# A change to a kernel

A Trainium2 kernel in Tile. Each change is traced through the code before it is run; then its result is given, and at the end why.

## The reference

~~~python
import jax, jax.numpy as jnp
from jax import lax
import numpy as np
D_MODEL = 1024
BATCH = 1
SEQ = 1024
DEPTH = 2
SB_HEADS = 8
SB_HEAD_DIM = 64
SB_WIDTH = SB_HEADS * SB_HEAD_DIM
MLA_HEADS = 8
MLA_NOPE_DIM = 64
MLA_ROPE_DIM = 32
MLA_V_DIM = 64
MLA_QK_DIM = MLA_NOPE_DIM + MLA_ROPE_DIM
MLA_Q_RANK = 384
MLA_KV_RANK = 256
MLA_WIDTH = MLA_HEADS * MLA_V_DIM
D_FF = 4 * D_MODEL
BLOCK_Q = 128
ROPE_THETA = 10000.0
NORM_EPS = 1e-6
N_MOD = 6
IN_WIDTHS = (SB_WIDTH, SB_WIDTH, SB_WIDTH, MLA_Q_RANK, MLA_KV_RANK, MLA_ROPE_DIM, D_MODEL, D_MODEL)
IN_DIM = sum(IN_WIDTHS)
kernel_name = "hybrid_stickbreaking_mla_sqrelu_adaln"
def _rms_norm(x, g):
    xf = x.astype(jnp.float32)
    y = xf * lax.rsqrt(jnp.mean(xf * xf, axis=-1, keepdims=True) + NORM_EPS)
    return y.astype(x.dtype) * g
def _split_cols(p, widths):
    outs, start = [], 0
    for w in widths:
        outs.append(p[..., start:start + w])
        start += w
    return outs
def _rope_tables(positions):
    inv_freq = 1.0 / (ROPE_THETA ** (jnp.arange(0, MLA_ROPE_DIM, 2, dtype=jnp.float32) / MLA_ROPE_DIM))
    ang = positions.astype(jnp.float32)[..., None] * inv_freq
    return jnp.cos(ang), jnp.sin(ang)
def _apply_rope(t, cos, sin):
    half = t.shape[-1] // 2
    t1, t2 = t[..., :half], t[..., half:]
    cs = cos[:, :, None, :].astype(t.dtype)
    sn = sin[:, :, None, :].astype(t.dtype)
    return jnp.concatenate([t1 * cs - t2 * sn, t2 * cs + t1 * sn], axis=-1)
def _stick_breaking_weights(z, mask):
    log_fail = jnp.where(mask, jax.nn.log_sigmoid(-z), 0.0)
    later = lax.cumsum(log_fail, axis=3, reverse=True) - log_fail
    return jnp.where(mask, jnp.exp(jax.nn.log_sigmoid(z) + later), 0.0)
def _softmax_weights(z, mask):
    return jax.nn.softmax(jnp.where(mask, z, -jnp.inf), axis=-1)
def _causal_block_attention(q, k, v, weight_fn, strict):
    seq = q.shape[1]
    scale = q.shape[-1] ** -0.5
    outs = []
    for t0 in range(0, seq, BLOCK_Q):
        end = t0 + BLOCK_Q
        z = jnp.einsum('bqhd,bkhd->bhqk', q[:, t0:end].astype(jnp.float32),
                       k[:, :end].astype(jnp.float32)) * scale
        t_idx = t0 + jnp.arange(BLOCK_Q)[:, None]
        s_idx = jnp.arange(end)[None, :]
        mask = (s_idx < t_idx) if strict else (s_idx <= t_idx)
        w = weight_fn(z, mask)
        outs.append(jnp.einsum('bhqk,bkhd->bqhd', w.astype(v.dtype), v[:, :end]))
    return jnp.concatenate(outs, axis=1)
def setup_inputs(seed: int = 0) -> dict:
    key = jax.random.key(seed)
    ks = jax.random.split(key, 20)
    def nrm(k, shape, fan_in):
        return jax.random.normal(k, shape, jnp.float32) * (fan_in ** -0.5)
    def gain(k, shape):
        return 1.0 + 0.05 * jax.random.normal(k, shape, jnp.float32)
    x = jax.random.normal(ks[0], (BATCH, SEQ, D_MODEL), jnp.float32)
    c = jax.random.normal(ks[1], (BATCH, D_MODEL), jnp.float32)
    offsets = jax.random.randint(ks[2], (BATCH, 1), 0, 1024, dtype=jnp.int32)
    positions = (offsets + jnp.arange(SEQ, dtype=jnp.int32)[None, :]).astype(jnp.int32)
    return {
        "x": x,
        "c": c,
        "positions": positions,
        "w_ada": nrm(ks[3], (DEPTH, D_MODEL, N_MOD * D_MODEL), D_MODEL),
        "b_ada": 0.02 * jax.random.normal(ks[4], (DEPTH, N_MOD * D_MODEL), jnp.float32),
        "g_mix_norm": gain(ks[5], (DEPTH, D_MODEL)),
        "w_in": nrm(ks[6], (DEPTH, D_MODEL, IN_DIM), D_MODEL),
        "g_q_lat": gain(ks[7], (DEPTH, MLA_Q_RANK)),
        "w_q_up": nrm(ks[8], (DEPTH, MLA_Q_RANK, MLA_HEADS * MLA_QK_DIM), MLA_Q_RANK),
        "g_kv_lat": gain(ks[9], (DEPTH, MLA_KV_RANK)),
        "w_kv_up": nrm(ks[10], (DEPTH, MLA_KV_RANK, MLA_HEADS * (MLA_NOPE_DIM + MLA_V_DIM)), MLA_KV_RANK),
        "w_sb_out": nrm(ks[11], (DEPTH, SB_WIDTH, D_MODEL), SB_WIDTH),
        "w_mla_out": nrm(ks[12], (DEPTH, MLA_WIDTH, D_MODEL), MLA_WIDTH),
        "w_mix_out": nrm(ks[13], (DEPTH, D_MODEL, D_MODEL), D_MODEL),
        "g_mlp_norm": gain(ks[14], (DEPTH, D_MODEL)),
        "w_up": nrm(ks[15], (DEPTH, D_MODEL, D_FF), D_MODEL),
        "w_down": nrm(ks[16], (DEPTH, D_FF, D_MODEL), D_FF),
        "g_final": gain(ks[17], (D_MODEL,)),
    }
def reference(x, c, positions, w_ada, b_ada, g_mix_norm, w_in, g_q_lat, w_q_up,
              g_kv_lat, w_kv_up, w_sb_out, w_mla_out, w_mix_out, g_mlp_norm,
              w_up, w_down, g_final):
    B, S, _ = x.shape
    cos, sin = _rope_tables(positions)
    c_act = jax.nn.silu(c)
    for l in range(DEPTH):
        mod = (c_act @ w_ada[l] + b_ada[l])[:, None, :]
        shift1, scale1, gate1, shift2, scale2, gate2 = jnp.split(mod, N_MOD, axis=-1)
        h = _rms_norm(x, g_mix_norm[l]) * (1.0 + scale1) + shift1
        p = h @ w_in[l]
        q_sb, k_sb, v_sb, q_lat, kv_lat, k_rope, gate_sb, gate_mla = _split_cols(p, IN_WIDTHS)
        o_sb = _causal_block_attention(
            q_sb.reshape(B, S, SB_HEADS, SB_HEAD_DIM),
            k_sb.reshape(B, S, SB_HEADS, SB_HEAD_DIM),
            v_sb.reshape(B, S, SB_HEADS, SB_HEAD_DIM),
            _stick_breaking_weights, strict=True)
        o_sb = o_sb.reshape(B, S, SB_WIDTH) @ w_sb_out[l]
        q = (_rms_norm(q_lat, g_q_lat[l]) @ w_q_up[l]).reshape(B, S, MLA_HEADS, MLA_QK_DIM)
        kv = (_rms_norm(kv_lat, g_kv_lat[l]) @ w_kv_up[l]).reshape(
            B, S, MLA_HEADS, MLA_NOPE_DIM + MLA_V_DIM)
        k_nope, v_mla = kv[..., :MLA_NOPE_DIM], kv[..., MLA_NOPE_DIM:]
        q_full = jnp.concatenate(
            [q[..., :MLA_NOPE_DIM], _apply_rope(q[..., MLA_NOPE_DIM:], cos, sin)], axis=-1)
        k_pe = _apply_rope(k_rope[:, :, None, :], cos, sin)
        k_full = jnp.concatenate(
            [k_nope, jnp.broadcast_to(k_pe, (B, S, MLA_HEADS, MLA_ROPE_DIM))], axis=-1)
        o_mla = _causal_block_attention(q_full, k_full, v_mla, _softmax_weights, strict=False)
        o_mla = o_mla.reshape(B, S, MLA_WIDTH) @ w_mla_out[l]
        merged = jax.nn.sigmoid(gate_sb) * o_sb + jax.nn.sigmoid(gate_mla) * o_mla
        x = x + gate1 * (merged @ w_mix_out[l])
        h = _rms_norm(x, g_mlp_norm[l]) * (1.0 + scale2) + shift2
        x = x + gate2 * (jnp.square(jax.nn.relu(h @ w_up[l])) @ w_down[l])
    return _rms_norm(x, g_final)
_drawn_inputs = setup_inputs
def setup_inputs(seed=0):
    import zlib
    import numpy as np
    out = dict(_drawn_inputs(seed))
    spreads = {}
    factors = {'g_q_lat': 8.0, 'g_kv_lat': 5.706}
    for name, (base, spread) in spreads.items():
        noise = np.random.default_rng([zlib.crc32(name.encode()), seed]).standard_normal(out[name].shape)
        drawn = base * np.exp(spread * noise) if base else spread * noise
        out[name] = __import__('jax').numpy.asarray(drawn.astype(out[name].dtype))
    for name, factor in factors.items():
        out[name] = (out[name] * factor).astype(out[name].dtype)
    return out
~~~

## The kernel

This version passes the check below. Parts that the changes do not touch are left out, as marked.

~~~python
import heapq
from contextlib import ExitStack
import numpy as np
import concourse.bass as bass
import concourse.tile as tile
from concourse import mybir
from concourse._compat import with_exitstack
F32 = mybir.dt.float32
F32R = mybir.dt.float32r
BF16 = mybir.dt.bfloat16
I32 = mybir.dt.int32
AF = mybir.ActivationFunctionType
# ... lines 13 to 16 left out
P = 128
S = 1024
D = 1024
KT = D // P
HALF = 512
DEPTH = 2
H = 8
HD = 64
QK_DIM = 96
QR = 384
KVR = 256
DFF = 4096
EPS = 1e-6
NEG = -1e30
# ... lines 31 to 43 stand in the diff
def cols(view):
    return view.rearrange("(k p) c -> p k c", p=P)
class View:
    def __init__(self, tile, chain=(), dims=None, box=None):
        self.tile, self.chain = tile, chain
        if box is None:
            dims = [(i, 0, n) for i, n in enumerate(tile.shape)]
            box = [(0, n) for n in tile.shape]
        self.dims, self.box = dims, box
    @property
    def shape(self):
        assert self.dims is not None
        return [b - a for _, a, b in self.dims]
    def __getitem__(self, key):
        chain = self.chain + (("__getitem__", (key,), {}),)
        if self.dims is None:
            return View(self.tile, chain, None, self.box)
        key = key if isinstance(key, tuple) else (key,)
        dims, box = [], list(self.box)
        for i, (d, a, b) in enumerate(self.dims):
# ... lines 64 to 67 left out
            if k.step is None or k.step > 0:
                lo, hi, step = k.indices(b - a)
                box[d] = (a + lo, a + hi)
                if step == 1:
                    dims.append((d, a + lo, a + hi))
                    continue
            return View(self.tile, chain, None, box)
        return View(self.tile, chain, dims, box)
    def _then(self, name, *a, keep=False, **k):
        return View(self.tile, self.chain + ((name, a, k),), self.dims if keep else None, self.box)
    def rearrange(self, *a, **k):
        return self._then("rearrange", *a, **k)
    def broadcast_to(self, *a):
        return self._then("broadcast_to", *a)
    def bitcast(self, dt):
        return self._then("bitcast", dt, keep=True)
    def resolve(self):
        ap = self.tile.get()
        for name, a, k in self.chain:
# ... lines 87 to 90 left out
        self.cls, self.shape, self.dtype, self.name = cls, list(shape), dtype, name
# ... lines 92 to 99 left out
    def rearrange(self, *a, **k):
        return View(self).rearrange(*a, **k)
# ... lines 102 to 105 left out
class Cls:
    def __init__(self, plan, name, slots, make):
        self.plan, self.name, self.slots, self.make = plan, name, list(slots), make
        self.tiles, self.next = [], 0
        for s in self.slots:
            plan.slot_users.setdefault(s, []).append(self)
class Op:
    __slots__ = ("i", "eng", "dur", "fn", "preds", "succs", "n", "ready", "start", "end", "dl", "news", "tiles", "func", "early")
# ... lines 114 to 130 left out
class Plan:
# ... lines 132 to 138 left out
    def tile(self, cls, shape, dtype, name):
        t = PTile(cls, shape, dtype, name)
        self.tiles.append(t)
        return t
    def record(self, engine, method, a, k):
# ... lines 144 to 146 left out
        for i, x in enumerate(a):
            if isinstance(x, View):
                (outs if i == 0 and "out" not in k else ins).append(x)
        for n, x in k.items():
            if isinstance(x, View):
                (outs if n in ("out", "accum_out") else ins).append(x)
        op = Op()
        op.i = len(self.ops)
        op.eng = ENG[engine]
# ... lines 156 to 241 left out
    def schedule(self):
# ... lines 243 to 296 left out
        while done < n:
# ... lines 298 to 307 left out
            for e in engines:
                while free[e] <= now + 1e-6:
                    fu, av = future[e], avail[e]
                    while fu and fu[0][0] <= now + 1e-6:
                        _, i = heapq.heappop(fu)
# ... lines 313 to 417 left out
class Trunk:
    def __init__(self, ctx, tc, I, out):
        self.I, self.out = I, out
# ... lines 421 to 432 left out
        slots = [f"s{i}" for i in range(46)]
        self.hs, self.ws, self.V = slots[:16], slots[16:22], slots[22:]
        self.T = self.cls("T", [f"t{i}" for i in range(6)])
# ... lines 436 to 450 left out
    def cls(self, name, slots):
        return Cls(self.plan, name, slots, self.make_sb)
    def weight_slots(self, *more):
        self.W = {"raw": self.cls("raw", self.ws[:2]), "parts": self.cls("parts", self.ws[2:] + [*more])}
    def vcls(self, name, *idx):
        return self.cls(name, [self.V[i] for i in idx])
    def tile(self, cls, shape, dtype=F32):
        self.uid += 1
        return self.plan.tile(cls, list(shape), dtype, f"{cls.name}_{self.uid}")
    def const(self, shape, dtype=F32):
        return self.tile(self.const_cls, shape, dtype)
    def full(self, cls, dtype=F32):
        return self.tile(cls, [P, S], dtype)
# ... lines 464 to 467 left out
    def dt(self, shape):
        return self.tile(self.dram_cls, shape)
# ... lines 470 to 488 left out
    def small_vectors(self):
        nc, I = self.nc, self.I
# ... lines 491 to 497 left out
        nc.scalar.copy(out=c, in_=ps)
# ... lines 499 to 503 left out
    def layer_vectors(self, l, bank):
        nc, I = self.nc, self.I
# ... lines 506 to 521 left out
    def rope_tables(self, tmp):
        nc, I = self.nc, self.I
# ... lines 524 to 527 left out
        for sl in HALVES:
# ... lines 529 to 564 left out
    def mod_finish(self, l, m, i=0, n=8):
        if m in (1, 4):
            dst = self.mod[l][:, m * 8 + i : m * 8 + i + n]
# ... lines 568 to 571 left out
    def modulation(self, l, parts):
        nc, I = self.nc, self.I
        if l not in self.mod:
            self.mod[l] = self.const([P, 48])
        def finish(m, c0, acc):
            hi, lo = (self.tile(self.A, [P, 256], F32R) for _ in range(2))
            nc.scalar.copy(out=hi, in_=acc)
            nc.gpsimd.tensor_sub(lo, acc, bc(hi))
            yield
            ps = self.bank("tp")
            for j in range(2):
                for i, t in enumerate((hi, lo)):
                    nc.tensor.matmul(
                        ps[:, 2 * j : 2 * j + 2], t[:, j * P : (j + 1) * P], self.ones[:, :2], start=i == 0, stop=i == 1
                    )
                    yield
            self.mod_sums(l, m * 8 + c0 // P, ps, 2)
            if c0 + 256 == D:
                self.mod_finish(l, m)
        before = iter(())
# ... lines 592 to 605 left out
        for _ in before:
# ... lines 607 to 610 left out
    def start(self, jobs):
        nc, I = self.nc, self.I
# ... lines 613 to 643 left out
        def modulate(k, src, sl):
            f = self.tmp()
            hi, lo = self.hh[k][:, sl], self.hl[k][:, sl]
# ... lines 647 to 650 left out
            nc.gpsimd.tensor_sub(lo, f, bc(hi))
        xin, scaled = load(0)
        a, b = HALVES
        turn(scaled, "pp", lambda k, ps: nc.scalar.copy(out=xT[k][:, b], in_=ps))
        turn(xin, "xps", lambda k, ps: nc.scalar.copy(out=xT[k][:, a], in_=ps))
        for c in range(2):
            for m in (1, 0):
                acc = self.tmp()
                for r in range(0, KT, 2):
                    w = self.tile(ac, [P, 2, HALF])
                    c0 = m * D + c * HALF
                    nc.sync.dma_start(out=w, in_=cols(I["w_ada"][0, r * P : (r + 2) * P, c0 : c0 + HALF]))
# ... lines 663 to 665 left out
                for j in range(4):
                    nc.tensor.matmul(
                        ps[:, 2 * j : 2 * j + 1], acc[:, j * P : (j + 1) * P], bc(self.ones[:, :1]), start=True, stop=True
# ... lines 669 to 671 left out
            if c == 0:
                ws = [job[0]() for job in jobs]
                banks = [self.bank("pp") for job in jobs]
            for k in range(4 * c, 4 * c + 4):
                modulate(k, xT[k][:, b], a)
                for ps, w in zip(banks, ws):
                    self.mm3_k(ps, w, self.hh, self.hl, a, k, KT)
# ... lines 679 to 681 left out
        turn(xin, "xps", lambda k, ps: nc.scalar.copy(out=xT[k][:, b], in_=ps))
        self.layer_vectors(1, "xps")
        self.psum("tp", "tp0", "tp1")
        return xT, ws, banks
# ... lines 686 to 693 left out
    def square_sum(self, acc, src, first, eng=None):
        nc = self.nc
        if first:
            nc.scalar.activation(out=acc, in_=src, func=AF.Square)
        else:
            sq = self.tmp()
            nc.scalar.activation(out=sq, in_=src, func=AF.Square)
            (eng or nc.vector).tensor_add(acc, acc, sq)
    def rstd(self, acc, width, tmp):
        nc = self.nc
        hi, lo = tmp(F32R), tmp(F32R)
        nc.scalar.copy(out=hi, in_=acc)
        nc.vector.tensor_sub(lo, acc, bc(hi))
        ps = self.bank("tp")
        nc.tensor.matmul(ps, self.ones, hi, start=True, stop=False)
        nc.tensor.matmul(ps, self.ones, lo, start=False, stop=True)
# ... lines 710 to 722 left out
    def new_h(self):
        self.H = self.cls("H", self.hs)
        h = [[self.tile(self.H, [P, 2, HALF], F32R) for k in range(KT)] for _ in HALVES]
        self.hh, self.hl = ([Part([h[hf][k][:, i] for hf in range(2)]) for k in range(KT)] for i in range(2))
    def norm_half(self, acc, xT, l, o, sl):
        R = self.rstd(acc, D, self.tmp)
        for k in range(KT):
            self.norm_tile(k, R, xT, l, o, sl)
    def norm_tile(self, k, R, xT, l, o, sl):
# ... lines 732 to 738 left out
        hi = self.hh[k][:, sl]
        nc.scalar.activation(out=hi, in_=t, func=AF.Identity, bias=shift)
        nc.vector.scalar_tensor_tensor(
            out=self.hl[k][:, sl], in0=t, scalar=shift, in1=bc(hi), op0=ALU.add, op1=ALU.subtract
        )
    def norm_blocks(self, acc, xT, l, o, hf, cf, cb):
        nc = self.nc
        R = self.rstd(acc, D, self.tmp)
        mod, sl = self.mod[l], HALVES[hf]
        fs, hs = [], []
        for b in range(4):
            f = self.tile(cf, [P, 2, HALF])
            for i in range(2):
                k = 2 * b + i
                shift, gs = mod[:, o + k : o + k + 1], mod[:, o + 8 + k : o + 9 + k]
                t = self.tmp()
                nc.vector.scalar_tensor_tensor(
                    out=t, in0=xT[k][:, sl], scalar=gs, in1=R, op0=ALU.mult, op1=ALU.mult
                )
                nc.scalar.activation(out=f[:, i], in_=t, func=AF.Identity, bias=shift)
# ... lines 759 to 768 stand in the diff
        for view, c0, c1 in pieces:
            self.nc.sync.dma_start(out=raw[:, :, c0:c1], in_=view)
        return self.split_w(raw, kt, width)
    def split_w(self, raw, kt, width=P):
        nc = self.nc
        hi, lo = (self.tile(self.W["parts"], [P, kt, width], F32R) for _ in range(2))
        nc.scalar.copy(out=hi, in_=raw)
        nc.gpsimd.tensor_sub(lo, raw, bc(hi))
        return hi, lo
# ... lines 778 to 781 left out
        mm(ps, a, xl[k][:, sl], start=False, stop=False)
        mm(ps, b, xh[k][:, sl], start=False, stop=k == kt - 1)
    def mm3(self, ps, w, xh, xl, sl, kt):
        for k in range(kt):
            self.mm3_k(ps, w, xh, xl, sl, k, kt)
    def product(self, a, b):
        ps = self.bank("pp")
# ... lines 789 to 834 stand in the diff
                for load, evac, m in jobs:
                    w = load()
                    ps = self.bank("pp")
                    self.mm3(ps[:m], w, xh, xl, sl, kt)
                    evac(ps, sl)
                    yield
        else:
            for load, evac, m in jobs:
                w = load()
                for sl in HALVES:
                    ps = self.bank("pp")
                    self.mm3(ps[:m], w, xh, xl, sl, kt)
                    evac(ps, sl)
                    yield
    def make_v(self, vd):
        nc = self.nc
        vT = self.full(self.c_vT)
        nc.sync.dma_start(out=vT, in_=vd)
        V = []
        for g in range(2):
# ... lines 855 to 863 left out
            hi, lo = v[:, :, 0:4:3, :], v[:, :, 1:3, :]
            nc.scalar.copy(out=hi, in_=ps)
            nc.vector.tensor_sub(lo, ps, bc(hi))
            V.append(v)
        return V
    def scores(self, j, passes, mask):
        nc = self.nc
        ps = self.bank("sc", (P, S))
        n = (j + 1) * P
        qs = slice(j * P, (j + 1) * P)
        for c0 in range(0, n, HALF):
            c1 = min(max(n, c0 + 256), c0 + HALF)
            for i, (q, k) in enumerate(passes):
# ... lines 877 to 882 left out
    def transposes(self, W, j, WT):
        nc = self.nc
        qo = (j % 2) * P
        for g in range(0, j + 1, 4):
# ... lines 887 to 894 left out
            nc.scalar.copy(out=hi, in_=ps[:, :c])
            nc.vector.tensor_sub(wl[:, :c, qo : qo + P], ps[:, :c], bc(hi))
    def new_wt(self, Q):
        WT = []
        for g in range((2 * Q + 2 + 3) // 4):
            WT.append([self.tile(c, [P, 4, 256], F32R) for c in (self.c_wth, self.c_wtl)])
        last = 2 * Q + 1
        for t in WT[last // 4]:
            self.nc.gpsimd.memset(bc(t[:, last % 4, 0:P]), 0.0)
        return WT
    def av(self, V, e, Q, WT, od):
# ... lines 906 to 908 left out
        for t in range(2):
            for kb in range(nk):
                nc.tensor.matmul(
                    acc, V[kb // 4][:, kb % 4, 2 * e : 2 * e + 2, :].rearrange("p a b -> p (a b)"),
# ... lines 913 to 918 left out
        nc.scalar.copy(out=o[mine], in_=acc[other])
        nc.vector.tensor_add(o[mine], acc[mine], o[mine])
        nc.sync.dma_start(out=od[mine, Q * 256 : (Q + 1) * 256], in_=o[mine])
    def sb_weights(self, ps, j):
        nc = self.nc
        n = (j + 1) * P
        F, W = self.full(self.c_F), self.full(self.c_W)
        nc.scalar.activation(out=F[:, :n], in_=ps[:, :n], func=AF.Sigmoid, scale=-0.125)
        nc.scalar.activation(out=W[:, :n], in_=ps[:, :n], func=AF.Sigmoid, scale=0.125)
# ... lines 928 to 931 left out
    def mla_weights(self, ps, j):
# ... lines 933 to 935 left out
        W = self.full(self.c_W)
# ... lines 937 to 943 left out
        if j in ON_ACT:
            nc.scalar.activation(out=W[:, :n], in_=W[:, :n], func=AF.Copy, scale=st[:, 3:4])
# ... lines 946 to 948 left out
    def attend(self, heads, v, weights, mask, od):
# ... lines 950 to 952 left out
        V = None
        LAG = 2
        for i in range(len(units) + LAG + 1):
# ... lines 956 to 961 left out
            if i == 0:
                V = v()
            if LAG <= i < len(units) + LAG:
# ... lines 965 to 967 left out
                self.transposes(Ws.pop(i - LAG), j, WTs[(h, j // 2)])
            if i >= LAG + 1:
                h, j = units[i - LAG - 1]
                if j % 2 == 1:
                    self.av(V, h, j // 2, WTs.pop((h, j // 2)), od)
            yield
    def keep(self, dst, func=AF.Copy):
        def evac(ps, sl):
            g = self.tmp()
            self.nc.scalar.activation(out=g, in_=ps, func=func)
            self.nc.sync.dma_start(out=dst[:, sl], in_=g)
        return evac
    def keep_split(self, d, tmp=None):
        def evac(ps, sl):
            hi, lo = (tmp or self.tmp)(F32R), (tmp or self.tmp)(F32R)
            self.nc.scalar.copy(out=hi, in_=ps)
            self.nc.vector.tensor_sub(lo, ps, bc(hi))
            self.nc.sync.dma_start(out=d[0, :, sl], in_=bc(hi))
            self.nc.sync.dma_start(out=d[1, :, sl], in_=bc(lo))
        return evac
    def two(self):
        return self.dt([2, P, S])
    def layer(self, l, xT, ssq, before):
        nc, I = self.nc, self.I
        win = lambda c0, n=P: cols(I["w_in"][l, :, c0 : c0 + n])
        win_w = lambda c0: lambda: self.load_w([(win(c0), 0, P)], KT)
        self.new_h()
        hh, hl = self.hh, self.hl
        qd, kd, vd, md, gd, od = {}, {}, {}, {}, {}, {}
        def qkv(p):
            qd[p], kd[p], vd[p] = self.two(), self.two(), self.dt([P, S])
            return [
                (win_w(p * P), self.keep_split(qd[p]), P),
                (win_w(512 + p * P), self.keep_split(kd[p]), P),
                (win_w(1024 + p * P), self.keep(vd[p]), P),
# ... lines 1003 to 1009 stand in the diff
        ltmp = lambda dtype=F32: self.tile(c_lt, [P, HALF], dtype)
        def lat_evac(m):
            b, first = (0, m == 0) if m < 3 else (1, m == 3)
            def evac(ps, sl):
                t = raw[m][:, sl]
                nc.scalar.copy(out=t, in_=ps)
                i = b, sl.start // HALF
                if first:
                    acc[i] = ltmp()
                    nc.scalar.activation(out=acc[i], in_=t, func=AF.Square)
                else:
                    sq = ltmp()
                    nc.scalar.activation(out=sq, in_=t, func=AF.Square)
                    nc.vector.tensor_add(acc[i], acc[i], sq)
            return evac
        def rope(ps, sl, n, out):
# ... lines 1026 to 1030 left out
            hi, lo = ltmp(F32R), ltmp(F32R)
            nc.scalar.copy(out=hi, in_=a)
            nc.vector.tensor_sub(lo, a, bc(hi))
            for i, t in enumerate((hi, lo)):
                for r in (0, 64) if n < 64 else (0,):
                    m = n if n < 64 else P
                    o = r // 64 * n
                    nc.sync.dma_start(out=out[i, o : o + m, sl], in_=bc(t[r : r + m]))
        kr = 2176
        def kr_w():
            raw = self.tile(self.W["raw"], [P, KT, P])
# ... lines 1042 to 1044 left out
            return self.split_w(raw, KT)
        def lat_norm(b, tiles, width, g):
            for hf, sl in enumerate(HALVES):
                R = self.rstd(acc[b, hf], width, ltmp)
                for i in tiles:
# ... lines 1050 to 1053 left out
                    nc.scalar.copy(out=lath[i][:, sl], in_=t)
                    nc.vector.tensor_sub(latl[i][:, sl], t, bc(lath[i][:, sl]))
        jobs = [(win_w(1536 + m * P), lat_evac(m), P) for m in range(5)]
        if l == 0:
            xT, ws, banks = self.start(jobs[:4])
        else:
            self.norm_half(ssq[0], xT, l, 0, HALVES[0])
            for _ in before:
                pass
            self.norm_half(ssq[1], xT, l, 0, HALVES[1])
        c_raw, c_lh, c_cs = self.vcls("lraw", *range(18, 23)), self.vcls("lh", *range(8, 13)), self.vcls("cs", 13, 14)
        raw = [self.full(c_raw) for i in range(5)]
        lath = [self.full(c_lh, F32R) for i in range(5)]
        c_ll = self.vcls("ll", *range(5))
        latl = [self.full(c_ll, F32R) for i in range(5)]
        c_lt = self.vcls("lt", 15, 16, 17, 23, *range(5, 8))
        x_d = [self.dt([P, S]) for k in range(KT)]
        for k in range(KT):
            nc.sync.dma_start(out=x_d[k], in_=xT[k])
        if l == 0:
            for (_, evac, _), ps in zip(jobs, banks):
                evac(ps, HALVES[0])
            for (_, evac, _), w in zip(jobs, ws):
                ps = self.bank("pp")
                self.mm3(ps, w, hh, hl, HALVES[1], KT)
                evac(ps, HALVES[1])
        self.weight_slots()
        if l > 0:
            for _ in self.linear(jobs[:4], hh, hl, KT, halves_first=True):
                pass
        for _ in self.linear(jobs[4:], hh, hl, KT):
            pass
        if l == 0:
            self.rope_tables(ltmp)
        cos, sin = self.full(c_cs), self.full(c_cs)
        nc.sync.dma_start(out=cos, in_=self.cos_d)
        nc.sync.dma_start(out=sin, in_=self.sin_d)
# ... lines 1091 to 1102 stand in the diff
            nc.sync.dma_start(out=raw, in_=cols(src[l, k0 * P : k1 * P, c0 : c0 + nh * width]))
            hi, lo = (self.tile(cls, raw.shape, F32R) for _ in range(2))
            o = 0
            for a, b in groups:
                n = nh * (b - a)
                view = lambda t: t[:, :, o : o + n].rearrange("p k (h c) -> p k h c", h=nh)
                x = raw.rearrange("p k (h c) -> p k h c", h=nh)[:, :, :, a:b]
                nc.scalar.copy(out=view(hi), in_=x)
                nc.gpsimd.tensor_sub(view(lo), x, view(bc(hi)))
                o += n
            return [(hi[:, k], lo[:, k]) for k in range(k1 - k0)]
        def q_parts(g):
            groups = ((0, 64), (64, 80), (80, 96))
            r = []
            for k0, k1 in ((0, 2), (2, 3)):
                r += by_heads(I["w_q_up"], k0, k1, g * 4 * QK_DIM, 4, QK_DIM, groups, c_qp)
            return r
        def kv_parts(p):
            return by_heads(I["w_kv_up"], 0, 2, 256 * p, 2, P, ((0, 64), (64, 128)), self.W["parts"])
        part = lambda w, c: lambda: [tuple(t[:, c : c + P] for t in k) for k in w]
        for p in range(4):
            mq[p], mk[p], mv[p] = self.two(), self.two(), self.dt([P, S])
# ... lines 1125 to 1127 left out
            for _ in self.linear([(q_w, self.keep_split(mq[p], ltmp), P)], lath, latl, 3):
                pass
            wkv = kv_parts(p)
            k_w, v_w = part(wkv, 0), part(wkv, P)
            kv_jobs = [(k_w, self.keep_split(mk[p], ltmp), P), (v_w, self.keep(mv[p]), P)]
            for _ in self.linear(kv_jobs, lath[3:], latl[3:], 2):
                pass
            if p % 2 == 0:
                g = p // 2
                qr_d[g] = self.two()
                w = part(wq, 2 * P)()
                for sl in HALVES:
# ... lines 1140 to 1180 stand in the diff
                r = slice(e * HD, (e + 1) * HD)
                q, k1, k2 = (self.full(self.c_q, F32R) for _ in range(3))
                nc.sync.dma_start(out=bc(q), in_=qd[p][:, r])
                for i, dst in enumerate((k1, k2)):
                    nc.sync.dma_start(out=bc(dst), in_=kd[p][i : i + 1, r].broadcast_to([2, HD, S]))
                return [(q, k1), (q, k2)]
            return load
        def mla_head(p, e):
            def load():
# ... lines 1190 to 1193 left out
                for i in range(2):
                    q, k = (self.tile(self.c_q, [QK_DIM, S], F32R) for _ in range(2))
                    nc.sync.dma_start(out=bc(q[0:HD]), in_=mq[p][i, r])
                    nc.sync.dma_start(out=bc(q[HD : HD + 16]), in_=qr_d[h // 4][i, rr[0]])
                    nc.sync.dma_start(out=bc(q[HD + 16 : QK_DIM]), in_=qr_d[h // 4][i, rr[1]])
                    nc.sync.dma_start(out=bc(k[0:HD]), in_=mk[p][i, r])
                    nc.sync.dma_start(out=bc(k[HD:QK_DIM]), in_=kpe_d[i])
# ... lines 1201 to 1204 left out
        self.c_V, self.c_vT = self.vcls("V", 21, 22, 23, 7), self.vcls("vT", 5)
        self.c_W = self.vcls("W", 6, 13, 14)
        self.c_wth, self.c_wtl = self.vcls("wth", 0, 2, 4, 16), self.vcls("wtl", 1, 3, 15, 17)
        q_slots = [*range(8, 13), 18, 19, 20]
        def outputs(b):
            his, los = [], []
            for p in range(4):
                hi, lo = self.full(self.H, F32R), self.full(self.H, F32R)
                for sl in HALVES:
                    t = self.tmp()
                    nc.sync.dma_start(out=t, in_=od[b, p][:, sl])
                    nc.scalar.copy(out=hi[:, sl], in_=t)
                    nc.vector.tensor_sub(lo[:, sl], t, bc(hi[:, sl]))
                his.append(hi)
                los.append(lo)
# ... lines 1220 to 1222 left out
        def sb_out():
            def evac(m):
                sd[m] = self.dt([P, S])
                def f(ps, sl):
                    g = self.tmp()
                    nc.sync.dma_start(out=g, in_=gd[m][:, sl])
                    nc.vector.tensor_mul(g, ps, g)
                    nc.sync.dma_start(out=sd[m][:, sl], in_=g)
                return f
# ... lines 1232 to 1238 stand in the diff
            ("mla", mla_head, self.mla_weights, self.mask_c, mv, MLA_STEPS),
        ):
            if name == "sb":
                self.c_q, self.c_F = self.vcls("sq", *q_slots[:6]), self.vcls("F", *q_slots[6:])
            else:
                self.c_q = self.vcls("mq", *q_slots)
                fill = self.chain([fill, sb_out()])
            for p in range(4):
                od[name, p] = self.dt([P, S])
                a = self.attend([head(p, e) for e in range(2)], lambda: self.make_v(vals[p]), weights, mask, od[name, p])
                self.interleave(a, 19, fill, steps[p], ada)
        for _ in self.chain([fill, ada]):
            pass
        self.wide_banks()
        xT = self.new_x()
        c_m = self.vcls("merged", *range(8, 24))
        mh, ml = [], []
        for k in range(KT):
            mh.append(self.full(c_m, F32R))
            ml.append(self.full(c_m, F32R))
        def merge(m):
            def evac(ps, sl):
# ... lines 1261 to 1266 stand in the diff
                nc.vector.tensor_sub(ml[m][:, sl], t, bc(mh[m][:, sl]))
            return evac
        oh, ol = outputs("mla")
        for _ in self.linear([(out_w(I["w_mla_out"], m), merge(m), P) for m in range(KT)], oh, ol, 4):
            pass
        for k in range(KT):
            nc.sync.dma_start(out=xT[k], in_=x_d[k])
        def update(m, go, ssq):
            g = self.mod[l][:, go + m : go + m + 1]
            def evac(ps, sl):
                x = xT[m][:, sl]
                nc.vector.scalar_tensor_tensor(out=x, in0=ps, scalar=g, in1=x, op0=ALU.mult, op1=ALU.add)
                if ssq is not None:
                    self.square_sum(ssq[sl.start // HALF], x, m == 0)
            return evac
        ssq = [self.tmp(), self.tmp()]
        mix_w = lambda m: lambda: self.load_w([(cols(I["w_mix_out"][l, :, m * P : (m + 1) * P]), 0, P)], KT)
        steps = self.linear([(mix_w(m), update(m, 16, ssq), P) for m in range(KT)], mh, ml, KT, halves_first=True)
        for _ in range(KT):
            next(steps)
        V, hs = self.V, self.hs
        c_f, c_b1 = self.cls("hf", hs[:8]), self.cls("b1", hs[8:])
        c_b12, c_b22 = self.cls("b12", V[8:12]), self.cls("b22", V[12:16])
        c_t13, c_t24 = self.cls("t13", V[16:]), self.cls("t24", V[:8])
        f0, h0 = self.norm_blocks(ssq[0], xT, l, 24, 0, c_f, (c_b1, c_b1))
        for _ in steps:
            pass
        f1, h1 = self.norm_blocks(ssq[1], xT, l, 24, 1, c_f, (c_b12, c_b22))
# ... lines 1295 to 1302 stand in the diff
        def hidden(f):
            where = (0, 7) if f % 2 == 0 else (1, 2)
            def evac(ps, sl):
                r = self.tmp()
                nc.scalar.activation(out=r, in_=ps, func=AF.Relu)
                nc.vector.tensor_mul(r, r, r)
                nc.sync.dma_start(out=hid[f // 2][:, where[sl.start // HALF]], in_=r)
            return evac
        def combine(m, u, v):
            ua, ub, va, vb = u[:, :HALF], u[:, HALF:], v[:, :HALF], v[:, HALF:]
            nc.vector.tensor_sub(vb, vb, ub)
            nc.vector.tensor_sub(ub, ub, ua)
            nc.vector.tensor_add(ua, vb, ua)
            nc.vector.tensor_sub(va, va, ua)
            for i, t in ((3, u), (5, v)):
                nc.sync.dma_start(out=hid[m][:, i : i + 2], in_=t.rearrange("p (a b) -> p a b", a=2))
        up_w = lambda f: lambda: self.load_w([(cols(I["w_up"][l, :, f * P : (f + 1) * P]), 0, P)], KT)
        for _ in self.linear([(up_w(f), hidden(f), P) for f in range(4)], xh, xl, KT, halves_first=True):
# ... lines 1321 to 1344 stand in the diff
            next(steps)
            next(ada, None)
        for _ in ada:
            pass
        return self.xT, ssq, steps
    def down(self, l, hid, x_d, ssq):
        nc = self.nc
        xT = self.xT = self.new_x()
        c_w, c_b, c_s = self.cls("wr", self.hs), self.cls("bo", self.V[8:]), self.cls("ws", self.ws)
        N = 8
# ... lines 1355 to 1367 left out
        def operand(c, i):
            if i in blocks:
                o, e = blocks[i]
                for p in range(4):
                    v = self.I["w_down"][l, c * 2 * N * P : (c + 1) * 2 * N * P, (2 * p + o) * P : (2 * p + o + 1) * P]
# ... lines 1373 to 1375 left out
            for j in range(N):
                t, h = self.tmp(), self.tile(c_b, [P, 2, HALF], F32R)
                nc.sync.dma_start(out=t, in_=hid[c * N + j][:, products[i][0]])
                nc.scalar.copy(out=h[:, 0], in_=t)
                nc.vector.tensor_sub(h[:, 1], t, bc(h[:, 0]))
                B.append(h)
# ... lines 1382 to 1384 left out
        for n, (c, i) in enumerate(order):
            now, B = B, operand(*order[n + 1]) if n + 1 < len(order) else None
            for p in range(4):
# ... lines 1388 to 1397 left out
                hi, lo = (self.tile(c_s, [P, N, P], F32R) for _ in range(2))
                nc.scalar.copy(out=hi, in_=w)
                nc.gpsimd.tensor_sub(lo, w, bc(hi))
                ps = self.bank("pp")
                mm = nc.tensor.matmul
                for k in range(N):
                    mm(ps, hi[:, k, :], now[k][:, 0], start=k == 0, stop=False)
                    mm(ps, hi[:, k, :], now[k][:, 1], start=False, stop=False)
                    mm(ps, lo[:, k, :], now[k][:, 0], start=False, stop=k == N - 1)
                for o, hf in products[i][1]:
                    m = 2 * p + o
                    x = xT[m][:, HALVES[hf]]
                    if (m, hf) not in loaded:
                        loaded.add((m, hf))
                        nc.sync.dma_start(out=x, in_=x_d[m][:, HALVES[hf]])
                    g = self.mod[l][:, 40 + m : 41 + m]
                    nc.vector.scalar_tensor_tensor(out=x, in0=ps, scalar=g, in1=x, op0=ALU.mult, op1=ALU.add)
                    if c == 1 and i == last[o, hf]:
                        self.square_sum(ssq[hf], x, p == 0 and o == 1)
                yield
    def pair_weights(self, w, c_raw, cls):
        nc = self.nc
        r = []
        for i in range(2):
            t = self.tile(c_raw, [P, 4, 256])
            nc.sync.dma_start(out=t, in_=cols(w[i * HALF : (i + 1) * HALF]))
            r.append(t)
        a11, a21, a12, a22 = (t[:, :, i * P : (i + 1) * P] for t in r for i in range(2))
        s1, s2, s3, s4 = (self.tile(self.T, [P, 4, P]) for _ in range(4))
        nc.vector.tensor_add(s1, a21, a22)
        nc.vector.tensor_sub(s2, s1, a11)
        nc.vector.tensor_sub(s3, a11, a21)
        nc.vector.tensor_sub(s4, a12, s2)
        out = []
        for pair in ((a11, s2), (s3, s1), (a22, a12), (s4,)):
            if len(pair) == 2:
                his, los = (self.tile(cls, [P, 2, 4, P], F32R) for _ in range(2))
                parts = [(his[:, i], los[:, i]) for i in range(2)]
            else:
                t = self.tile(cls, [P, 2, 4, P], F32R)
                parts = [(t[:, 0], t[:, 1])]
            for src, (hi, lo) in zip(pair, parts):
                nc.scalar.copy(out=hi, in_=src)
                nc.gpsimd.tensor_sub(lo, src, bc(hi))
                out.append((hi, lo))
        a11, s2, s3, s1, a22, a12, s4 = out
        return a11, s3, a12, a22, s1, s2, s4
    @staticmethod
    def chain(gens):
        for g in gens:
            yield from g
    @staticmethod
    def interleave(a, na, b, nb, c):
        done = 0
        for i, _ in enumerate(a):
# ... lines 1453 to 1501 left out
def kernel(**inputs):
# ... lines 1503 to 1505 left out
    arrays, I = {}, {}
    for name in _INS + ["rope_const"]:
        a = rope_const() if name == "rope_const" else np.ascontiguousarray(inputs[name])
        arrays[f"in_{name}"] = a
        I[name] = nc.dram_tensor(f"in_{name}", a.shape, mybir.dt.from_np(a.dtype), kind="ExternalInput").ap()
# ... lines 1511 to 1515 left out
~~~

## The check

Each version is built for the chip and then run in the instruction-level simulator with its race detector on. The run must end, and the outputs must be finite and agree with the reference within bounds. A version can fail by a data race, a semaphore race, a deadlock, NaN or inf, wrong values, a read of memory that it has not written, or a refusal by the build. The simulator fills memory that was never written with NaN and refuses most reads of bytes that still belong to an earlier tile. Tile gives a tile its slot at its first write; tiles of one tag take their slots in the order in which the code first writes them, while other ready work may be reordered; a deadlock over slots is found when the kernel is built.

## Change 1, to the kernel above

~~~diff
--- before.py
+++ after.py
@@ -31,13 +31,8 @@
 TWO_PI = 6.283185307179586
 MAGIC = 12582912.0
 HALVES = (slice(0, HALF), slice(HALF, S))
-SB_STEPS = (4, 4, 4, 4)
-MLA_STEPS = (5, 5, 5, 4)
-GATES = 8
-MID = 3
-CHAIN = 6
-LOOP = 0
-LATE = 3
+SB_STEPS = (5, 6, 6, 6)
+MLA_STEPS = (4, 4, 4, 6)
 ON_ACT = (0, 2, 4, 6)
 def bc(ap):
     return ap.bitcast(F32)
@@ -759,10 +754,10 @@
             fs.append(f)
             hs.append(self.split_block(f, cb[b // 2]))
         return fs, hs
-    def split_block(self, f, cls, eng=None):
+    def split_block(self, f, cls):
         hi, lo = (self.tile(cls, [P, 2, HALF], F32R) for _ in range(2))
         self.nc.scalar.copy(out=hi, in_=f)
-        (eng or self.nc.vector).tensor_sub(lo, f, bc(hi))
+        self.nc.vector.tensor_sub(lo, f, bc(hi))
         return hi, lo
     def load_w(self, pieces, kt, width=P):
         raw = self.tile(self.W["raw"], [P, kt, width])
@@ -789,46 +784,11 @@
         mm = self.nc.tensor.matmul
         for k in range(4):
             ah, al = a[0][:, k, :], a[1][:, k, :]
-            bh, bl = b[k]
+            bh, bl = (t[:, k % 2] for t in b[k // 2])
             mm(ps, ah, bh, start=k == 0, stop=False)
             mm(ps, ah, bl, start=False, stop=False)
             mm(ps, al, bh, start=False, stop=k == 3)
         return ps
-    def right_operands(self, f0, f1, c13, c24):
-        T = {}
-        for out, a, b, dst, cls in ((1, 2, 0, 0, c13), (3, 3, 2, 2, c13), (2, 3, 0, 3, c24), (4, 3, 1, 1, c24)):
-            T[out] = []
-            for j in range(2):
-                t = [f0[j], f0[2 + j], f1[j], f1[2 + j]]
-                self.nc.vector.tensor_sub(t[dst], t[a], t[b])
-                hi, lo = self.split_block(t[dst], cls, self.nc.gpsimd)
-                T[out] += [(hi[:, i], lo[:, i]) for i in range(2)]
-        return T
-    def strassen(self, jobs, B11, B21, B22, T, c_raw, c_parts, c_u, ada):
-        nc = self.nc
-        for w, finish in jobs:
-            a, S3, c, d, S1, S2, S4 = self.pair_weights(w, c_raw, c_parts)
-            u, v = self.full(c_u), self.full(c_u)
-            next(ada, None)
-            p1 = self.product(a, B11)
-            nc.scalar.copy(out=u[:, :HALF], in_=p1)
-            p6 = self.product(S2, T[2])
-            nc.vector.tensor_add(u[:, HALF:], p6, u[:, :HALF])
-            next(ada, None)
-            p7 = self.product(S3, T[3])
-            nc.vector.tensor_add(v[:, :HALF], p7, u[:, HALF:])
-            p5 = self.product(S1, T[1])
-            nc.vector.tensor_add(v[:, HALF:], p5, v[:, :HALF])
-            nc.vector.tensor_add(u[:, HALF:], p5, u[:, HALF:])
-            next(ada, None)
-            p4 = self.product(d, T[4])
-            nc.vector.tensor_sub(v[:, :HALF], v[:, :HALF], p4)
-            p2 = self.product(c, B21)
-            nc.vector.tensor_add(u[:, :HALF], p2, u[:, :HALF])
-            next(ada, None)
-            p3 = self.product(S4, B22)
-            nc.vector.tensor_add(u[:, HALF:], p3, u[:, HALF:])
-            finish(u, v)
     def linear(self, jobs, xh, xl, kt, halves_first=False):
         if halves_first:
             for sl in HALVES:
@@ -1003,7 +963,7 @@
             ]
         def gate(m):
             gd[m] = self.dt([P, S])
-            return (win_w(2208 + m * P), self.keep(gd[m], AF.Sigmoid), P)
+            return (win_w(2208 + m * P), self.keep(gd[m], AF.Sigmoid if m < 8 else AF.Copy), P)
         kpe_d = self.dt([2, 32, S])
         qr_d, mq, mk, mv = {}, {}, {}, {}
         acc = {}
@@ -1091,12 +1051,8 @@
         lat_norm(0, range(0, 3), QR, "g_q_lat")
         lat_norm(1, range(3, 5), KVR, "g_kv_lat")
         kr_job = (kr_w, lambda ps, sl: rope(ps, sl, 16, kpe_d), P)
-        rest = [gate(m) for m in range(GATES, 16)]
-        mid = qkv(0) + rest[:MID] + qkv(1)
-        rest = rest[MID:]
-        for _ in self.linear([kr_job] + mid[:CHAIN], hh, hl, KT):
+        for _ in self.linear([kr_job] + qkv(0) + [gate(m) for m in range(4)], hh, hl, KT):
             pass
-        mid = mid[CHAIN:]
         c_qp, c_lt = self.vcls("qp", 16, 17, *range(18, 24)), self.vcls("lt2", 15, 5, 6, 7)
         def by_heads(src, k0, k1, c0, nh, width, groups, cls):
             raw = self.tile(self.W["raw"], [P, k1 - k0, nh * width])
@@ -1140,41 +1096,8 @@
                     ps = self.bank("pp")
                     self.mm3(ps, w, lath, latl, sl, 3)
                     rope(ps, sl, 64, qr_d[g])
-            if p < LOOP:
-                for _ in self.linear([mid.pop(0)], hh, hl, KT):
-                    pass
-        for _ in self.linear(mid[:-LATE], hh, hl, KT):
-            pass
-        c_f = self.vcls("hf", *range(8, 16))
-        fs = []
-        for sl in HALVES:
-            fs.append([])
-            for b in range(4):
-                f = self.tile(c_f, [P, 2, HALF])
-                for i in range(2):
-                    nc.vector.tensor_add(f[:, i], bc(hh[2 * b + i][:, sl]), bc(hl[2 * b + i][:, sl]))
-                fs[-1].append(f)
-        T = self.right_operands(*fs, self.vcls("t13", *range(16, 24)), self.vcls("t24", *range(8)))
-        for _ in self.linear(mid[-LATE:], hh, hl, KT):
-            pass
-        def gates(m):
-            gd[m], gd[m + 1] = self.dt([P, S]), self.dt([P, S])
-            def finish(*uv):
-                for i, t in enumerate(uv):
-                    nc.scalar.activation(out=t, in_=t, func=AF.Sigmoid)
-                    nc.sync.dma_start(out=gd[m + i], in_=t)
-            return finish
-        B11, B21, B22 = (
-            [(hh[k][:, sl], hl[k][:, sl]) for k in ks]
-            for ks, sl in ((range(4), HALVES[0]), (range(4, 8), HALVES[0]), (range(4, 8), HALVES[1]))
-        )
-        g0 = 2208
-        pairs = [(I["w_in"][l, :, g0 + m * P : g0 + (m + 2) * P], gates(m)) for m in range(0, GATES, 2)]
-        slots = self.ws + self.V[8:16]
-        self.strassen(
-            pairs, B11, B21, B22, T, self.cls("pr", slots[:2]), self.cls("pw", slots[2:11]), self.cls("u", slots[11:]), iter(())
-        )
-        self.weight_slots()
+            for _ in self.linear([gate(4 + p)], hh, hl, KT):
+                pass
         self.attention_banks()
         def sb_head(p, e):
             def load():
@@ -1232,7 +1155,9 @@
             oh, ol = outputs("sb")
             yield from self.linear([(out_w(I["w_sb_out"], m), evac(m), P) for m in range(KT)], oh, ol, 4)
         sd = {}
-        fill = self.linear(qkv(2) + qkv(3) + rest, hh, hl, KT)
+        fill = [self.linear(qkv(p + 1), hh, hl, KT) for p in range(3)]
+        fill += [self.linear([gate(m) for m in range(8, 16)], hh, hl, KT)]
+        fill = self.chain(fill)
         ada = self.modulation(0, [2, 3, 4, 5]) if l == 0 else iter(())
         for name, head, weights, mask, vals, steps in (
             ("sb", sb_head, self.sb_weights, self.mask_s, vd, SB_STEPS),
@@ -1261,6 +1186,7 @@
                 g, t = self.tmp(), self.tmp()
                 nc.sync.dma_start(out=g, in_=gd[m + 8][:, sl])
                 nc.sync.dma_start(out=t, in_=sd[m][:, sl])
+                nc.scalar.activation(out=g, in_=g, func=AF.Sigmoid)
                 nc.vector.tensor_mul(g, ps, g)
                 nc.vector.tensor_add(t, g, t)
                 nc.scalar.copy(out=mh[m][:, sl], in_=t)
@@ -1295,8 +1221,14 @@
         for k in range(KT):
             nc.sync.dma_start(out=x_d[k], in_=xT[k])
         xh, xl = ([Part([h[k // 2][i][:, k % 2] for h in (h0, h1)]) for k in range(KT)] for i in range(2))
-        T = self.right_operands(f0, f1, c_t13, c_t24)
-        B11, B21, B22 = ([(t[0][:, i], t[1][:, i]) for t in h for i in range(2)] for h in (h0[:2], h0[2:], h1[2:]))
+        T = {}
+        for out, a, b, dst, cls in ((1, 2, 0, 0, c_t13), (3, 3, 2, 2, c_t13), (2, 3, 0, 3, c_t24), (4, 3, 1, 1, c_t24)):
+            T[out] = []
+            for j in range(2):
+                t = [f0[j], f0[2 + j], f1[j], f1[2 + j]]
+                nc.vector.tensor_sub(t[dst], t[a], t[b])
+                T[out].append(self.split_block(t[dst], cls))
+        B11, B21, B22 = h0[:2], h0[2:], h1[2:]
         NP = DFF // P // 2
         hid = [self.dt([P, 8, HALF]) for m in range(NP)]
         ada = self.modulation(l + 1, range(6)) if l + 1 < DEPTH else iter(())
@@ -1321,24 +1253,41 @@
             pass
         wslots = self.ws + hs[:8] + V[8:12]
         c_pr, c_pw, c_u = self.cls("pr", wslots[:2]), self.cls("pw", wslots[2:14]), self.cls("u", wslots[14:])
-        def store(m):
-            def finish(u, v):
-                for t in (v, u):
-                    nc.scalar.activation(out=t, in_=t, func=AF.Relu)
-                    nc.scalar.activation(out=t, in_=t, func=AF.Square)
-                nc.sync.dma_start(out=hid[m][:, 0], in_=u[:, :HALF])
-                nc.sync.dma_start(out=hid[m][:, 1:3], in_=v.rearrange("p (a b) -> p a b", a=2))
-                combine(m, u, v)
-                if m in (3, 5):
-                    u, v = self.full(c_u), self.full(c_u)
-                    i = m // 2 - 1
-                    nc.sync.dma_start(out=u[:, :HALF], in_=hid[i][:, 0])
-                    nc.sync.dma_start(out=u[:, HALF:], in_=hid[i][:, 7])
-                    nc.sync.dma_start(out=v.rearrange("p (a b) -> p a b", a=2), in_=hid[i][:, 1:3])
-                    combine(i, u, v)
-            return finish
-        pairs = [(I["w_up"][l, :, 2 * m * P : 2 * (m + 1) * P], store(m)) for m in range(2, NP)]
-        self.strassen(pairs, B11, B21, B22, T, c_pr, c_pw, c_u, ada)
+        for m in range(2, DFF // P // 2):
+            a, S3, c, d, S1, S2, S4 = self.pair_weights(I["w_up"][l, :, 2 * m * P : 2 * (m + 1) * P], c_pr, c_pw)
+            u, v = self.full(c_u), self.full(c_u)
+            next(ada, None)
+            p1 = self.product(a, B11)
+            nc.scalar.copy(out=u[:, :HALF], in_=p1)
+            p6 = self.product(S2, T[2])
+            nc.vector.tensor_add(u[:, HALF:], p6, u[:, :HALF])
+            next(ada, None)
+            p7 = self.product(S3, T[3])
+            nc.vector.tensor_add(v[:, :HALF], p7, u[:, HALF:])
+            p5 = self.product(S1, T[1])
+            nc.vector.tensor_add(v[:, HALF:], p5, v[:, :HALF])
+            nc.vector.tensor_add(u[:, HALF:], p5, u[:, HALF:])
+            next(ada, None)
+            p4 = self.product(d, T[4])
+            nc.vector.tensor_sub(v[:, :HALF], v[:, :HALF], p4)
+            p2 = self.product(c, B21)
+            nc.vector.tensor_add(u[:, :HALF], p2, u[:, :HALF])
+            next(ada, None)
+            p3 = self.product(S4, B22)
+            nc.vector.tensor_add(u[:, HALF:], p3, u[:, HALF:])
+            for t in (v, u):
+                nc.scalar.activation(out=t, in_=t, func=AF.Relu)
+                nc.scalar.activation(out=t, in_=t, func=AF.Square)
+            nc.sync.dma_start(out=hid[m][:, 0], in_=u[:, :HALF])
+            nc.sync.dma_start(out=hid[m][:, 1:3], in_=v.rearrange("p (a b) -> p a b", a=2))
+            combine(m, u, v)
+            if m in (3, 5):
+                u, v = self.full(c_u), self.full(c_u)
+                i = m // 2 - 1
+                nc.sync.dma_start(out=u[:, :HALF], in_=hid[i][:, 0])
+                nc.sync.dma_start(out=u[:, HALF:], in_=hid[i][:, 7])
+                nc.sync.dma_start(out=v.rearrange("p (a b) -> p a b", a=2), in_=hid[i][:, 1:3])
+                combine(i, u, v)
         ssq = [self.tmp(), self.tmp()]
         steps = self.down(l, hid, x_d, ssq)
         for _ in range(48):
~~~

### Trace

1. Hunks in diff order.
 - Constants: `SB_STEPS` becomes `(5, 6, 6, 6)`, `MLA_STEPS` becomes `(4, 4, 4, 6)`; `GATES`, `MID`, `CHAIN`, `LOOP`, `LATE` go.
 - `split_block`: loses `eng`, always VectorE.
 - `product`: takes blocks `[P, 2, HALF]` and indexes `b[k // 2]`, `t[:, k % 2]`; `right_operands` and `strassen` are removed.
 - `gate`: Sigmoid for m < 8, Copy for m >= 8.
 - Linear before the latent loop: `kr_job`, `qkv(0)`, gates 0 to 3.
 - Latent loop: gate 4+p on each trip; the attention-side Strassen and its classes `hf`, `t13`, `t24`, `pr`, `pw`, `u` go, with a second `weight_slots()`.
 - Fill: `qkv(1)`, `qkv(2)`, `qkv(3)`, gates 8 to 15.
 - `merge`: a Sigmoid on g, in place.
 - MLP: `T`, `B11`, `B21`, `B22` as block lists; the Strassen loop is written inline for m = 2 to 15.

2. Removed names. The printed uses of `GATES`, `MID`, `CHAIN`, `LOOP`, `LATE` were in the removed lines, and `rest` left the fill line too. `self.strassen` and `self.right_operands` lose both callers. No printed dangling name remains.

3. `product` shapes. `B11 = h0[:2]` holds two (hi, lo) pairs of `[P, 2, HALF]`. For k = 0, `b[0]`, index 0; k = 1, `b[0]`, index 1; k = 3, `b[1]`, index 1. Each right operand is `[P, 512]`, one PSUM bank of fp32. `T[out].append(self.split_block(...))` gives two pairs as well, and `T` is read only by `product`. The chain opens with `start=k == 0` and closes at k = 3. Legal and equal to the old flattened lists.

4. The in-place differences. Out 1 is written to t[0] from t[2] - t[0]; out 3 to t[2] from t[3] - t[2]; out 2 to t[3] from t[3] - t[0]. Does the third read a destroyed t[0]? It would, but t[0] then holds T1 and the removed `right_operands` has the same tuple list, in the same order: T2 = t3 - T1 is the Winograd form, B22 - (B12 - B11). The algebra holds.

5. Inline Strassen. The sequence p1, p6, p7, p5, p4, p2, p3 matches the removed method line for line, with the same `u` and `v` halves. Relu and Square precede the DMA to `hid[m]`, and `combine` follows. At m = 3 and m = 5, blocks 0 and 1 are fetched from `hid[0]` and `hid[1]`, written by `hidden` earlier. `split_block` on VectorE reads and writes SBUF only. Closed.

6. Gates. `gd[0]` to `gd[7]` are written through Sigmoid: 0 to 3 in the first linear, 4 to 7 in the loop. `sb_out` multiplies by `gd[m]` directly: right. `gd[8]` to `gd[15]` hold raw values, and `merge` applies Sigmoid after the DMA into g and before `tensor_mul(g, ps, g)`. ScalarE SBUF to SBUF, legal. One sigmoid each way. Closed.

7. Slots. Does dropping the second `weight_slots()` leave stale classes? The removed Strassen took `self.ws` for other classes, which is why it had to be redone; now the first raw/parts pair stays valid until attention. V slots go from `qp`, `lt2`, `lh`, `ll` straight to the attention classes after their last recorded reads. Nothing in printed lines holds one open. The hidden scheduler rules are left out.

8. Who writes `qd[p]`, `kd[p]`, `vd[p]` before head p reads them? Formerly `mid` held `qkv(0)` and `qkv(1)`, both recorded before attention. Now only `qkv(0)` is; `qkv(1)` is the first part of the fill. The list comprehension calls `qkv(p + 1)` at once, so the DRAM tiles exist by name, but their writes are recorded only as the generator advances.

9. Steps per qkv. `linear` without `halves_first` yields after each `evac(ps, sl)`: three jobs by two halves, 6 steps. The order for `qkv(1)` is q half 0, q half 1, k half 0, k half 1, v half 0, v half 1. Readers therefore need 6, 12 and 18 fill steps before p = 1, 2, 3.

10. Steps given. `self.interleave(a, 19, fill, steps[p], ada)`: `attend` has `len(units) + LAG + 1` trips; with 2 heads of 8 query blocks, 16 + 2 + 1 = 19, so the second argument is the trip count and the fourth the fill count to spread over it. The cumulative counts are 5, 11, 17 against 6, 12, 18. For the old constants, `qkv(2)` and `qkv(3)` needed 6 by p = 2 and 12 by p = 3; `(4, 4, 4, 4)` gave 8 and 12, enough. The new counts are one short every time.

11. Can the missing step run before the read at p = 1? `for i, _ in enumerate(a)` advances `attend` first, and its trip 0 runs `if i == 0: V = v()` before its first yield. So `make_v(vd[1])` is recorded before any fill step of that interleave. It does `nc.sync.dma_start(out=vT, in_=vd)` over all 1024 columns. After five steps only `dst[:, sl]` for columns 0 to 511 of `vd[1]` has been recorded; columns 512 to 1023 are still to come. The body of `interleave` is left out: a loop that runs one step beyond its count would give exactly 6 at p = 1, 13 and 20 later, and would save it. The parameter name and `done = 0` point to exactly `nb`, not to one more, but this is not printed.

12. Consequence if the count is exact. Dependencies follow recorded order, so the later write of `vd[1]` is a write after the read and nothing makes the read wait for it. It is program order, not a missing wait, so no race. In layer 0 that half of a fresh DRAM tile holds NaN. Unless the simulator refuses that read, it goes into `vT`, through the TensorE transposes into V for key blocks 4 to 7, and into `av`, whose matmuls multiply it by the weights. Zero weights do not remove NaN. The same happens with `vd[2]` and `vd[3]`. q and k are complete in time: 4 steps cover them, and at p = 2 and p = 3 only the last v half is missing.

13. MLA reads. `mq`, `mk`, `mv`, `qr_d` are all finished in the latent loop, so `MLA_STEPS` carries only gates 8 to 15 and `sb_out`: 18 + 16 + 16 = 50 fill steps in all, 41 taken, and `for _ in self.chain([fill, ada])` drains the rest before `merge` reads `gd` and `sd`. Closed.

14. Weighing. The Strassen and gate rewrites hold. The one fault is the fill count of `SB_STEPS[0] = 5` against 6 steps of `qkv(1)`, met in layer 0 at head pair 1 on every schedule, provided `interleave` gives exactly its count. The forecast is NaN from the unwritten half of `vd[1]`. Reported as a read of unwritten memory is the second choice; a pass rests on the left-out loop giving one extra step.

Verdict before the run: it produces NaN or inf (chance of passing: 36 in 100).

### Result

The version produced NaN or inf.

~~~text
NonfiniteError: dram_460_3100 has 65536 nan elements, 50%
~~~

## Trying a fix

Steps 9 to 11 found it. A `[P, S]` DRAM tile holds 131072 elements, so 65536 NaN, 50%, is one unwritten half, most likely of `vd[1]`. The change's `SB_STEPS` sums to 5, 11, 17 where 6, 12, 18 are needed; raising its first entry repairs all three.

~~~diff
--- before.py
+++ after.py
@@ -32,5 +32,5 @@
 MAGIC = 12582912.0
 HALVES = (slice(0, HALF), slice(HALF, S))
-SB_STEPS = (5, 6, 6, 6)
+SB_STEPS = (6, 6, 6, 6)
 MLA_STEPS = (4, 4, 4, 6)
 ON_ACT = (0, 2, 4, 6)
~~~

The sums become 6, 12, 18, so both halves of `vd[1]`, `vd[2]` and `vd[3]` are recorded before `make_v` loads each. The exact reach is likely enough, since the old constants also met `qkv(3)` with exactly 12 steps. The last 8 gates and `sb_out` are still drained before `merge`. One more fill step shifts the schedule slightly and adds no tile. The remaining risk is a second fault behind the NaN or a left-out spreading rule. Chance of passing: 90 in 100.

The patched version passed the check.

The pass confirms that one more fill step in the first interleave removes the NaN, and so that the count reaches 6 there; it does not confirm that the numbered tile was `vd[1]`, nor that its NaN half was unwritten rather than computed from NaN. The patch cures the fault and gives up no rewrite of the change, only the lower count of its first entry. No step is spare: 6, 12 and 18 are exactly what is needed. The patched version was not run on a chip.

## Why change 1 failed

The deciding rule is that conflicting accesses are ordered as recorded, so a write recorded after a read waits for the read, never the reverse. The order of recording is read from the code. The kernel records into its own `Plan` first, and the lines of `record` and `schedule` that order its operations are left out; that they keep this order is inferred, and the two runs agree with it. Before the change, `mid` recorded `qkv(1)` before attention, and `(4, 4, 4, 4)` gave 8 and 12 against 6 and 12. On hardware (not run) the read would return whatever that DRAM already held, so the attention output could be wrong.

The trace in hindsight. The forecast was right. Steps 9 to 12 decided it, and the numbers of steps 9 and 10 hold when recounted, as does step 13: 23 + 18 = 41 of 50, and 42 in the patched version. Step 11 left open whether `interleave` gives exactly its count; the failure with 5 and the pass with 6 indicate that it gives no extra step. Step 12's path through transposes rests on left-out lines of `make_v`, and the message stops at the DRAM tile, so that path is not shown. The patched version keeps every other rewrite, so those of steps 3 to 7 raised no fault in the check.

To carry over. When producer work is moved into a filler advanced by a step count, compare the cumulative counts with the yields each consumer needs before its first recorded read, including a read on the consumer's first trip.
